# A change to a kernel

A Trainium2 kernel in raw Bass. Each change is traced through the code before it is run; then its result is given, and at the end why.

## The inputs

From the reference program:

~~~python
D_MODEL = 1024
BATCH = 1
SEQ = 128
DEPTH = 2
DEC_BATCH = 1
DEC_SEQ = 512
PAST_LEN = 128
GRID_W = 64
HEAD_DIM = 64
FNET_GROUPS = 8
FNET_GROUP_DIM = 64
FNET_WIDTH = FNET_GROUPS * FNET_GROUP_DIM
CONV_WIDTH = 512
CONV_K = 31
ATTN_HEADS = 8
ATTN_KV_HEADS = 2
ATTN_GROUP = ATTN_HEADS // ATTN_KV_HEADS
ATTN_Q = ATTN_HEADS * HEAD_DIM
ATTN_KV = ATTN_KV_HEADS * HEAD_DIM
WIN_HEADS = 8
WIN_KV_HEADS = 2
WIN_GROUP = WIN_HEADS // WIN_KV_HEADS
WIN_Q = WIN_HEADS * HEAD_DIM
WIN_KV = WIN_KV_HEADS * HEAD_DIM
WINDOW = 128
Q_BLOCK = 128
ROPE_THETA = 10000.0
N_BRANCH = 4
IN_SIZES = (FNET_WIDTH, 2 * CONV_WIDTH, ATTN_Q, ATTN_KV, ATTN_KV, WIN_Q, WIN_KV, WIN_KV, N_BRANCH * D_MODEL)
IN_COLS = sum(IN_SIZES)
N_KEYS = 128
N_EXPERTS = N_KEYS * N_KEYS
PEER_HEADS = 8
PEER_QDIM = 256
PEER_HALF = PEER_QDIM // 2
PEER_TOPK = 16
PEER_CHUNK = 128
EPS = 1e-6
NEG_INF = -1e30
kernel_name = "hybrid_diffusion_prefix_peer_step"
~~~

The reference program's inputs, by name, type and shape:

~~~text
x_prompt: float32 [1, 128, 1024]
x_sample: float32 [1, 512, 1024]
cache_attn_k: float32 [1, 2, 128, 2, 64]
cache_attn_v: float32 [1, 2, 128, 2, 64]
cache_win_k: float32 [1, 2, 128, 2, 64]
cache_win_v: float32 [1, 2, 128, 2, 64]
c: float32 [1, 1024]
c_ctx: float32 [1024]
norm1_g: float32 [2, 1024]
norm2_g: float32 [2, 1024]
w_ada: float32 [2, 1024, 6144]
b_ada: float32 [2, 6144]
w_in: float32 [2, 1024, 7168]
b_gate: float32 [2, 4, 1024]
w_fourier_out: float32 [2, 512, 1024]
conv_dw: float32 [2, 31, 512]
conv_b: float32 [2, 512]
conv_ln_g: float32 [2, 512]
conv_ln_b: float32 [2, 512]
w_conv_out: float32 [2, 512, 1024]
q_norm_g: float32 [2, 64]
k_norm_g: float32 [2, 64]
w_attn_out: float32 [2, 512, 1024]
win_sink: float32 [2, 8]
w_win_out: float32 [2, 512, 1024]
w_out: float32 [2, 1024, 1024]
w_peer_q: float32 [2, 1024, 2048]
peer_subkeys: float32 [2, 2, 128, 128]
peer_u: float32 [2, 16384, 1024]
peer_v: float32 [2, 16384, 1024]
final_norm_g: float32 [1024]
~~~

## The kernel

This version passes the check below. Parts that the changes do not touch are left out, as marked.

~~~python
from contextlib import ExitStack
import numpy as np
import concourse.bass as bass
from concourse import mybir
F32 = mybir.dt.float32
I32 = mybir.dt.int32
U32 = mybir.dt.uint32
ALU = mybir.AluOpType
ACT = mybir.ActivationFunctionType
AX = mybir.AxisListType
P = 128
D = 1024
DEPTH = 2
KD = D // P
TILES = 5
TOK = TILES * P
LAT = TOK - P
HALF = TOK // 2
HEADS, KVH, HD = 8, 2, 64
GROUP = HEADS // KVH
UNITS = 2 * HEADS
TAPS = 31
PAD = TAPS // 2
CONV = 512
CJ = CONV // P
SPAN = P + 2 * PAD + LAT
CPAD = SPAN + 2 * PAD
EXPERTS = 16384
PH = 8
TOPK = 16
SLOTS = PH * TOPK
EPS = 1e-6
SCALE = HD ** -0.5
NEG = -1e30 / SCALE
N_MOD, N_CP, N_QP, N_MG, N_OP, N_PQ = 24, 4, 8, 32, 4, 8
AT_CP = N_MOD
AT_QP = AT_CP + N_CP
AT_MG = AT_QP + N_QP
AT_OP = AT_MG + N_MG
AT_PQ = AT_OP + N_OP
LOADS = AT_PQ + N_PQ
WS = 4
SLOT_W = 2048
ROW = 2 * D
RING = 10
NG = 4
GROUPS = SLOTS // NG
N_GROUPS = TILES * GROUPS
PE_G = NG - 1
DIAGS = 2 * PE_G
PP = {}
_o = 0
for _n, _w in (("n1", KD), ("n2", KD), ("bada", 48), ("bg", 32), ("cw", CJ * TAPS), ("cb", CJ), ("lg", CJ), ("lb", CJ)):
    PP[_n] = (_o, _w)
    _o += _w
PPW = _o
class Sig:
    def __init__(self, sem, per, first):
        self.sem, self.per, self.first = sem, per, first
    def at(self, layer, n):
        return layer * self.per + (n + self.first)
class Small:
    def __init__(self, a):
        self.hs = a[:, 0:256]
        self.cand = a[:, 256:512]
        self.EQ = a[:, 512:1024].rearrange("p (c k a) -> p c k a", c=2, k=TOPK)
        self.sv = a[:, 1024:1056].rearrange("p (c k) -> p c k", c=2)
        self.si = a[:, 1056:1088].bitcast(U32).rearrange("p (c k) -> p c k", c=2)
# ... lines 69 to 75 left out
SMALL = 1264
def program(nc, ws, cst, tabs, masks, ppd, cvec, rowd, fing, skd, kcd, vcd, tables, xin,
            y_out, nk_out):
    with ExitStack() as ctx:
        def sb(name, shape, dt=F32):
            return ctx.enter_context(nc.sbuf_tensor(name, shape, dt))
        def sig(name, per=1, first=0):
            return Sig(ctx.enter_context(nc.semaphore(name)), per, first)
        x = sb("x", [P, TILES, D])
        hT = sb("hT", [P, KD, TOK])
        A = sb("A", [P, 2560 + 1792 + 6400])
        Fin = A[:, 0:2560].rearrange("p (t n) -> p t n", t=TILES)
        V = A[:, 2560:4352].rearrange("p (b n) -> p b n", b=7)
        TM = A[:, 4352:10752].rearrange("p (t n) -> p t n", t=TILES)
        SC = A[:, 0:10240].rearrange("p (t h k) -> p t h k", t=TILES, h=UNITS)
        M = sb("M", [P, TILES * D])
        convh = M[:, 0:CJ * CPAD].rearrange("p (j n) -> p j n", j=CJ)
        SQ = M[:, 0:CJ * SPAN].rearrange("p (j n) -> p j n", j=CJ)
        G = M[:, 2880:4160].rearrange("p (c n) -> p c n", c=2)
        RSTD = M[:, 4192:4192 + SPAN]
        Pb = [M[:, i * 640:(i + 1) * 640] for i in range(2)]
        PT = [M[:, 1280 + i * 640:1280 + (i + 1) * 640] for i in range(2)]
        MK = M[:, 2560:3584]
        QO = M[:, 3584:4608]
        mT = M[:, :].rearrange("p (k n) -> p k n", k=KD)
        h2 = M[:, :].rearrange("p (t n) -> p t n", t=TILES)
        B = sb("B", [P, 10240 + WS * SLOT_W])
        BR = B[:, 0:10240].rearrange("p (b j n) -> p b j n", b=4, j=CJ)
        YC = B[:, 5120:5120 + CJ * SPAN].rearrange("p (j n) -> p j n", j=CJ)
        Wt = [B[:, 10240 + s * SLOT_W:10240 + (s + 1) * SLOT_W] for s in range(WS)]
        XS = [B[:, 0:1024], B[:, 1024:2048]]
        JX = B[:, 3584:4608]
        AR = B[:, 0:6 * 256]
        QS = [B[:, 2048 + i * 640:2048 + (i + 1) * 640] for i in range(2)]
        R = sb("R", [P, 5376])
        ring = [B[:, i * ROW:(i + 1) * ROW] for i in range(RING - 1)] + [R[:, 0:ROW]]
        CS = R[:, 0:4096].rearrange("p (c t n) -> p c t n", c=2, t=4)
        C1, S1 = R[:, 4096:4224], R[:, 4224:4352]
        qT = R[0:64, 0:2048].rearrange("p (u n) -> p u n", u=UNITS)
        kTa = R[0:64, 2048:3584].rearrange("p (v n) -> p v n", v=KVH)
        kTw = R[0:64, 3584:5376].rearrange("p (v n) -> p v n", v=KVH)
        nrm = [R[:, 4400 + i * 50:4450 + i * 50] for i in range(3)]
        grow = R[:, 0:4096].rearrange("p (v s n) -> p v s n", v=2, s=2)
        EI = R[:, 4096:4096 + TILES * SLOTS].bitcast(I32)
        GT = R[:, 4736:4736 + TILES * SLOTS]
        T = sb("T", [P, 640])
        QN = [T[:, 0:512], M[:, 4608:5120]]
        SG = [TM[:, 0, 0:640], TM[:, 0, 640:1280]]
        PR = TM[:, 1, 0:640]
        hf = hT[:, :, :].rearrange("p k n -> p (k n)")
        acc = [hf[:, 0:1024], hf[:, 1024:2048]]
        early, steady = Small(R[:, 0:SMALL]), Small(hf[:, 2048:2048 + SMALL])
        diag = [hf[:, 3840 + i * P:3840 + (i + 1) * P] for i in range(DIAGS)]
        dots, gel = T[:, 0:2 * SLOTS], T[:, 2 * SLOTS:4 * SLOTS]
        cs = sb("cs", [P, 4, P])
        ident, onesD, BC, BSn = [cs[:, i, :] for i in range(4)]
# ... lines 132 to 137 left out
        skT = sb("skT", [P, 2, P])
        wgt = skT[:, :, :].rearrange("p c n -> p (c n)")
        adaT = sb("adaT", [P, 48, 2])
        aff = sb("aff", [P, 2, 4, KD])
        s1 = sb("s1", [P, 4 * TILES])
        sm = sb("sm", [P, 8, 2])
        ps = ctx.enter_context(nc.psum_tensor("ps", [P, 8, 512], F32))
# ... lines 145 to 196 left out
        ot_ev = sig("ot_ev", TILES, 1)
        rw_dg = sig("rw_dg", 8)
        rw_ps = sig("rw_ps", 8)
        rw_ev = sig("rw_ev", 8, 2)
        mg_g = sig("mg_g", N_MG)
        mg_sg = sig("mg_sg", N_MG)
        mg_ev = sig("mg_ev", N_MG, 2)
        mg_m = sig("mg_m", KD)
        op_ps = sig("op_ps", TILES - 1)
        op_x = sig("op_x", TILES)
        h2_ps = sig("h2_ps", TILES)
        h2_ev = sig("h2_ev", TILES)
        sk_in = sig("sk_in", 16)
        pq_ps = sig("pq_ps", UNITS // 2)
        pq_q = sig("pq_q", UNITS)
        pq_sp = sig("pq_sp", UNITS)
        pq_s = sig("pq_s", UNITS, 2)
        ei_ok = sig("ei_ok", TILES * PH)
        got = [sig(f"got{b}", 16 * N_GROUPS * NG // RING) for b in range(RING)]
        g_exp = sig("g_exp", TILES)
        u_done = sig("u_done", N_GROUPS)
        u_act = sig("u_act", N_GROUPS)
        wgt_ok = sig("wgt_ok", N_GROUPS)
        diag_ok = sig("diag_ok", N_GROUPS * PE_G)
        dve_used = sig("dve_used", N_GROUPS)
        pe_used = sig("pe_used", N_GROUPS * PE_G, DIAGS)
        tile_done = sig("tile_done", TILES)
        early_ok = sig("early_ok", 1)
        nk_done = sig("nk_done", 16 * 4)
        f_g = sig("f_g")
        f_ss = sig("f_ss")
        f_sq = sig("f_sq")
        f_y = sig("f_y")
        out_done = sig("out_done")
        block = ctx.enter_context(nc.Block())
        @block.sync
        def _(sp):
            for dst, src in ((x[:, :, :], xin.rearrange("(t p) n -> p t n", p=P)),
                             (cs[:, :, :], cst[:, 0:512].rearrange("p (c n) -> p c n", c=4)),
                             (rope[:, :, :, :], cst[:, 512:1024].rearrange("p (c t n) -> p c t n", c=2, t=4)),
                             (io[:, :], cst[:, 1024:1024 + 2 * TOPK + DEPTH]),
                             (pp[:, :, :], ppd.rearrange("p (l n) -> p l n", l=DEPTH)),
                             (cT[:, :, 0:2], cvec.rearrange("p (k s) -> p k s", k=KD)),
                             (row[:, :, :], rowd.partition_broadcast(P))):
                sp.dma_start(dst, src).then_inc(cst_in.sem, 16)
            for l in range(0, DEPTH):
                sp.wait_ge(layer_done.sem, layer_done.at(l, 0))
                sp.dma_start(R[:, 0:4352], tabs[:, :]).then_inc(tab_in.sem, 16)
                sp.dma_start(skT[:, :, :], skd[bass.ds(l * P, P), :].rearrange("p (c n) -> p c n", c=2))\
                    .then_inc(sk_in.sem, 16)
                def load(n, s, width):
                    sp.wait_ge(w_used.sem, w_used.at(l, n + 1 - WS))
                    sp.dma_start(Wt[s][:, 0:width], ws[bass.ds((l * LOADS + n) * P, P), 0:width])\
                        .then_inc(w_in[s].sem, 16)
                for q in range(0, AT_MG // WS):
                    for s in range(WS):
                        load(q * WS + s, s, SLOT_W)
                sp.wait_ge(fo_ops.sem, fo_ops.at(l, CJ))
                sp.wait_ge(ln_o.sem, ln_o.at(l, 1))
                sp.dma_start(MK, masks[:, :]).then_inc(kv_in.sem, 16)
                sp.dma_start(kTa[:, :, 4 * P:5 * P], kcd[bass.ds(l * 2 * HD, HD), :]
                             .rearrange("p (v n) -> p v n", v=KVH)).then_inc(kv_in.sem, 16)
                sp.dma_start(kTw[:, :, 6 * P:7 * P], kcd[bass.ds(l * 2 * HD + HD, HD), :]
                             .rearrange("p (v n) -> p v n", v=KVH)).then_inc(kv_in.sem, 16)
                sp.dma_start(V[:, 6, :], vcd[bass.ds(l * P, P), :]).then_inc(kv_in.sem, 16)
                sp.wait_ge(kq_ok.sem, kq_ok.at(l, 1))
                for i, src in enumerate((TM[:, 0, 512:640], V[:, 0, 0:128], TM[:, 0, 1152:1280], V[:, 0, 128:256])):
                    sp.dma_start(nk_out[bass.ds((l + i * DEPTH) * P, P), :], src).then_inc(nk_done.sem, 16)
                for q in range(AT_MG // WS, AT_OP // WS):
                    for s in range(WS):
                        load(q * WS + s, s, 12 * P)
                for q in range(AT_OP // WS, LOADS // WS):
                    for s in range(WS):
                        load(q * WS + s, s, SLOT_W)
            sp.wait_ge(layer_done.sem, DEPTH + 1)
            sp.dma_start(R[:, 0:D], fing.partition_broadcast(P)).then_inc(f_g.sem, 16)
            sp.wait_ge(f_y.sem, TILES)
            sp.dma_start(y_out.rearrange("(t p) n -> p t n", p=P), h2).then_inc(out_done.sem, 16)
            sp.wait_ge(out_done.sem, 16)
            sp.wait_ge(nk_done.sem, 64 * DEPTH)
        @block.gpsimd
        def _(pool):
            for l in range(0, DEPTH):
                pool.wait_ge(layer_done.sem, layer_done.at(l, 0))
                pool.memset(convh, 0.0)
                pool.memset(V[:, 5, :], 0.0).then_inc(pads.sem, 1)
                pool.wait_ge(fo_ops.sem, fo_ops.at(l, CJ))
                pool.memset(kTw[:, :, 5 * P:6 * P], 0.0).then_inc(pads.sem, 1)
                def queries(n):
                    flat = A[:, 4352:10752]
                    pool.tensor_copy(QN[0], flat[:, bass.ds(n * 1280 + 640, 512)])
                    pool.tensor_copy(QN[1], flat[:, bass.ds(n * 1280, 512)]).then_inc(qs_ok.sem, 1)
                pool.wait_ge(kq_ok.sem, kq_ok.at(l, 1))
                pool.wait_ge(ln_n.sem, ln_n.at(l, 1))
                queries(0)
                for n in range(1, TILES):
                    pool.wait_ge(qt_ps.sem, qt_ps.at(l, n))
                    queries(n)
                pool.wait_ge(pq_s.sem, pq_s.at(l, UNITS))
                for n in range(N_GROUPS * NG):
                    if n % TOPK == 0:
                        pool.wait_ge(ei_ok.sem, ei_ok.at(l, n // TOPK + 1))
                    if n >= RING:
                        g, i = divmod(n - RING, NG)
                        if i == 0:
                            pool.wait_ge(dve_used.sem, dve_used.at(l, g + 1))
                        else:
                            pool.wait_ge(pe_used.sem, pe_used.at(l, g * PE_G + i))
                    if n == RING - 1:
                        pool.wait_ge(early_ok.sem, early_ok.at(l, 1))
                    pool.indirect_dma_start(
                        out=ring[n % RING], out_offset=None, in_=tables[:, :],
                        in_offset=bass.IndirectOffsetOnAxis(ap=EI[:, n:n + 1], axis=0),
                    ).then_inc(got[n % RING].sem, 16)
        @block.tensor
        def _(pe):
            def arrived(l, n, s):
                pe.wait_ge(w_in[s].sem, w_in[s].at(l, (n + 1) * 16))
            def norm_transposes(l, first):
                for t in range(TILES):
                    bk = 4 + (t % 2) * 2
                    pe.wait_ge(n_xs.sem, n_xs.at(l, first + t + 1))
                    if t >= 2:
                        pe.wait_ge(n_ht.sem, n_ht.at(l, first + t - 1))
                    for k in range(KD):
                        last = pe.transpose(ps[:, bk + k // 4, (k % 4) * P:(k % 4 + 1) * P], XS[t % 2][:, k * P:(k + 1) * P], ident)
                    last.then_inc(n_tp.sem, 1)
            pe.sem_inc(w_used.sem, WS)
            pe.wait_ge(silu_c.sem, 1)
            pe.wait_ge(c_pad.sem, 1)
            psm = ps[:, :, :].rearrange("p b n -> p (b n)")
            for l in range(0, DEPTH):
# ... lines 329 to 358 left out
                for q in range(0, N_QP // WS):
                    for s in range(WS):
                        arrived(l, q + AT_QP // WS, s)
                        for t in range(TILES):
                            g = s * TILES + t
                            pe.wait_ge(qp_ev.sem, qp_ev.at(l, q * WS * TILES + g + 1 - 4))
                            for k in range(KD):
                                last = pe.matmul(ps[:, g % 4, 0:256], hT[:, k, t * P:(t + 1) * P],
                                                 Wt[s][:, k * 256:(k + 1) * 256], start=(k == 0), stop=(k == KD - 1))
                            last.then_inc(qp_ps.sem if t < TILES - 1 else w_used.sem, 1)
                pe.wait_ge(qp_ev.sem, qp_ev.at(l, N_QP * TILES))
                pe.wait_ge(tab_in.sem, tab_in.at(l, 16))
                h = SPAN // 2
                def channel_means(src, bank0):
                    for bank in range(2):
                        for j in range(CJ):
                            last = pe.matmul(ps[:, bank0 + bank, 0:h], onesD, src[:, j, bank * h:(bank + 1) * h],
                                             start=(j == 0), stop=(j == CJ - 1))
                    return last
                pe.wait_ge(cv_y.sem, cv_y.at(l, 1))
                channel_means(YC, 2).then_inc(ln_mp.sem, 1)
# ... lines 380 to 404 left out
                def attention(n, t):
# ... lines 406 to 430 left out
                    def transpose_part(u, i):
                        split = dve_blocks(t, u)
                        bank, o = (4, i) if i < split else (5, i - split)
                        return pe.transpose(ps[:, bank, o * P:(o + 1) * P], Pb[u % 2][:, i * P:(i + 1) * P], ident)
                    def value_part(u, i):
                        c = (u % HEADS) // GROUP * HD + windowed(u) * P
                        if t is None:
                            values = V[:, 0, c:c + HD]
                        elif not windowed(u):
                            values = V[:, (1, 2, 3, 4, 6)[i], c:c + HD]
                        elif i < 3:
                            values = A[:, 2560:4352][:, bass.ds((t + i) * 256 + c, HD)]
                        else:
                            values = V[:, 6, c:c + HD]
                        return pe.matmul(ps[:, 6 + u % 2, 0:HD], PT[u % 2][:, i * P:(i + 1) * P], values,
                                         start=(i == 0), stop=(i == blocks(t, u) - 1))
                    def transposes_and_values(u):
# ... lines 448 to 452 left out
                        pe.wait_ge(a_pd.sem, a_pd.at(l, u0 + u))
                        if nt and u < 2:
                            pe.wait_ge(ot_ev.sem, ot_ev.at(l, n))
                        if nv:
# ... lines 457 to 474 left out
                    last.then_inc(ot_ps.sem, 1)
                attention(0, None)
                pe.wait_ge(kv_in.sem, kv_in.at(l, 64))
                pe.wait_ge(pads.sem, pads.at(l, 2))
# ... lines 479 to 528 left out
                for q in range(0, N_PQ // WS):
                    def key_scores(i):
                        hp = q * 8 + i
                        pe.wait_ge(pq_q.sem, pq_q.at(l, hp + 1))
                        pe.wait_ge(pq_s.sem, pq_s.at(l, hp - 1))
                        for t in range(TILES):
                            last = pe.matmul(ps[:, (i % 2) * 2 + t // 4, (t % 4) * P:(t % 4 + 1) * P],
                                             QS[i % 2][:, t * P:(t + 1) * P], skT[:, i % 2, :], start=True, stop=True)
                        last.then_inc(pq_sp.sem, 1)
                    for i in range(8):
                        s = i // 2
                        if i % 2 == 0:
                            arrived(l, q + AT_PQ // WS, s)
                        for b in range(2):
                            for k in range(KD):
                                c = k * 256 + (i % 2) * P
                                last = pe.matmul(ps[:, 4 + (i % 2) * 2 + b, 0:HALF], Wt[s][:, c:c + P],
                                                 hT[:, k, b * HALF:(b + 1) * HALF], start=(k == 0), stop=(k == KD - 1))
                        last.then_inc(w_used.sem if i % 2 else pq_ps.sem, 1)
                        if i:
                            key_scores(i - 1)
                    key_scores(7)
                for g in range(N_GROUPS):
                    t, gt = divmod(g, GROUPS)
                    bk = 4 + (t % 2) * 2
                    if gt == 0 and t >= 2:
                        pe.wait_ge(tile_done.sem, tile_done.at(l, t - 1))
                    for i in range(1, NG):
                        p = g * PE_G + i - 1
                        v_row = ring[(g * NG + i) % RING][:, D:ROW]
                        pe.wait_ge(diag_ok.sem, diag_ok.at(l, p + 1))
                        for c in range(2):
                            mm = pe.matmul(ps[:, bk + c, :], diag[p % DIAGS], v_row[:, c * 512:(c + 1) * 512],
                                           start=(gt == 0 and i == 1), stop=(gt == GROUPS - 1 and i == NG - 1))
                        mm.then_inc(pe_used.sem, 1)
        @block.scalar
        def _(act):
            def norm(l, first, kind):
                n = first // TILES + 1
                act.wait_ge(n_ssq.sem, n_ssq.at(l, n))
                act.activation(s1[:, TILES:2 * TILES], s1[:, 0:TILES], ACT.Sqrt).then_inc(n_sq.sem, 1)
                for t in range(TILES):
                    bk = 4 + (t % 2) * 2
                    act.wait_ge(n_tp.sem, n_tp.at(l, first + t + 1))
                    for k in range(KD):
                        last = act.activation(hT[:, k, t * P:(t + 1) * P], ps[:, bk + k // 4, (k % 4) * P:(k % 4 + 1) * P],
                                              ACT.Identity, bias=aff[:, min(t, 1), 2 * kind + 1, k:k + 1],
                                              scale=aff[:, min(t, 1), 2 * kind, k:k + 1])
                    last.then_inc(n_ht.sem, 1)
            act.sem_inc(qp_ev.sem, 4)
            act.sem_inc(fo_g.sem, 1)
            act.sem_inc(fo_o.sem, 1)
# ... lines 581 to 586 left out
            for l in range(0, DEPTH):
                ppl = pp[:, :, :].rearrange("p l n -> p (l n)")
                def par(name, i):
                    return ppl[:, bass.ds(l * PPW + (PP[name][0] + i), 1)]
                act.wait_ge(aff_ok.sem, aff_ok.at(l, 1))
                norm(l, 0, 0)
# ... lines 593 to 599 left out
                for c in range(N_QP):
                    for t in range(TILES):
                        g = c * TILES + t
                        if t < TILES - 1:
                            act.wait_ge(qp_ps.sem, qp_ps.at(l, c * (TILES - 1) + t + 1))
                        else:
                            act.wait_ge(w_used.sem, w_used.at(l, AT_QP + c + 1))
                        src = ps[:, g % 4, 0:256]
# ... lines 608 to 613 left out
                        elif c == 5:
                            last = act.copy(V[:, t, :], src)
                        else:
                            last = act.copy(Fin[:, t, (c - 6) * 256:(c - 5) * 256], src)
                        last.then_inc(qp_ev.sem, 1)
# ... lines 619 to 646 left out
                for t in range(TILES):
                    blk = 5 if t == 0 else t - 1
                    act.copy(kTa[:, :, blk * P:(blk + 1) * P], ps[0:HD, t, 0:256].rearrange("p (v n) -> p v n", v=2))
                    last = act.copy(kTw[:, :, t * P:(t + 1) * P], ps[0:HD, t, 256:512].rearrange("p (v n) -> p v n", v=2))
                last.then_inc(kt_ev.sem, 1)
                def attention(n, t):
# ... lines 653 to 655 left out
                    def exps(u):
# ... lines 657 to 661 left out
                        if nb == 5:
                            src = ps[:, bk:bk + 2, 0:HALF]
                            dst = Pb[e].rearrange("p (i n) -> p i n", i=2)
                        else:
                            src, dst = ps[:, bk, 0:nb * P], Pb[e][:, 0:nb * P]
                        if windowed(u):
# ... lines 668 to 670 left out
                    def pt_copy(u):
                        nb, split = blocks(t, u), dve_blocks(t, u)
                        if nb == split:
                            act.sem_inc(a_pa.sem, 1)
                            return
                        act.wait_ge(a_t.sem, a_t.at(l, u0 + u + 1))
                        if u >= 2:
                            act.wait_ge(a_o.sem, a_o.at(l, u0 + u - 1))
                        act.copy(PT[u % 2][:, split * P:nb * P], ps[:, 5, 0:(nb - split) * P]).then_inc(a_pa.sem, 1)
# ... lines 680 to 687 left out
                    act.copy(brf[:, 0:4, bass.ds(n * P, P)], ps[:, 5, :].rearrange("p (j n) -> p j n", n=P))\
                        .then_inc(ot_ev.sem, 1)
                attention(0, None)
                for t in range(0, TILES - 1):
                    attention(t + 1, t)
# ... lines 693 to 708 left out
                for q in range(0, UNITS // 2):
                    for i in range(2):
                        if i == 0:
                            act.wait_ge(pq_ps.sem, pq_ps.at(l, q + 1))
                        else:
                            act.wait_ge(w_used.sem, w_used.at(l, q + (AT_PQ + 1)))
                        act.wait_ge(pq_s.sem, pq_s.at(l, q * 2 + i - 1))
                        act.copy(QS[i].rearrange("p (b n) -> p b n", b=2), ps[:, 4 + 2 * i:6 + 2 * i, 0:HALF])\
                            .then_inc(pq_q.sem, 1)
                for g in range(N_GROUPS):
                    t, gt = divmod(g, GROUPS)
                    if gt == 0:
                        act.wait_ge(ei_ok.sem, ei_ok.at(l, (t + 1) * PH))
                        gates = GT[:, t * SLOTS:(t + 1) * SLOTS]
                        act.activation(gates, gates, ACT.Exp).then_inc(g_exp.sem, 1)
                    c = g * NG % (2 * SLOTS)
                    act.wait_ge(u_done.sem, u_done.at(l, g + 1))
                    act.activation(gel[:, c:c + NG], dots[:, c:c + NG], ACT.Gelu_apprx_tanh).then_inc(u_act.sem, 1)
                    act.wait_ge(wgt_ok.sem, wgt_ok.at(l, g + 1))
                    for i in range(1, NG):
                        p = g * PE_G + i - 1
                        act.wait_ge(pe_used.sem, pe_used.at(l, p + 1 - DIAGS))
                        act.activation(diag[p % DIAGS], ident, ACT.Copy, scale=wgt[:, c + i:c + i + 1]).then_inc(diag_ok.sem, 1)
            act.wait_ge(f_ss.sem, 1)
            act.activation(s1[:, TILES:2 * TILES], s1[:, 0:TILES], ACT.Sqrt).then_inc(f_sq.sem, 1)
        @block.vector
        def _(v):
            def square_sum(t):
                return v.scalar_tensor_tensor(out=JX, in0=x[:, t, :], scalar=1.0, in1=x[:, t, :], op0=ALU.mult, op1=ALU.mult,
                                              accum_out=s1[:, 2 * TILES + t:2 * TILES + t + 1])
            def inverse_roots(ssq, sq, at_sq):
                v.drain()
                v.tensor_scalar(out=s1[:, 0:TILES], in0=s1[:, 2 * TILES:3 * TILES], scalar1=1.0 / D, scalar2=EPS,
                                op0=ALU.mult, op1=ALU.add).then_inc(ssq.sem, 1)
                v.wait_ge(sq.sem, at_sq)
                v.reciprocal(s1[:, 3 * TILES:4 * TILES], s1[:, TILES:2 * TILES])
                v.drain()
            def norm(l, first):
                inverse_roots(n_ssq, n_sq, n_sq.at(l, first // TILES + 1))
                for t in range(TILES):
                    if t >= 2:
                        v.wait_ge(n_tp.sem, n_tp.at(l, first + t - 1))
                    v.tensor_scalar(out=XS[t % 2], in0=x[:, t, :], scalar1=s1[:, 3 * TILES + t:3 * TILES + t + 1], scalar2=None,
                                    op0=ALU.mult).then_inc(n_xs.sem, 1)
            xf = x[:, :, :].rearrange("p t n -> p (t n)")
# ... lines 754 to 758 left out
            v.sem_inc(pq_s.sem, 2)
            v.sem_inc(pe_used.sem, DIAGS)
            v.wait_ge(cst_in.sem, 7 * 16)
            v.sem_inc(layer_done.sem, 1)
            for l in range(0, DEPTH):
                ppl = pp[:, :, :].rearrange("p l n -> p (l n)")
                rowl = row[:, :, :].rearrange("p l n -> p (l n)")
                def par(name, i=0, n=1):
                    return ppl[:, bass.ds(l * PPW + (PP[name][0] + i), n)]
                def rowp(o, n):
                    return rowl[:, bass.ds(l * (2 * HD + HEADS) + o, n)]
                v.wait_ge(w_used.sem, w_used.at(l, N_MOD))
                v.tensor_copy(AR.rearrange("p (b n) -> p b n", b=3), ps[:, 0:3, :]).then_inc(mod_ev.sem, 1)
# ... lines 772 to 774 left out
                for m in range(2 * N_MOD // WS):
                    src = ps[:, 4 + m // 4, (m % 4) * P:(m % 4 + 1) * P].rearrange("p (s c) -> p s c", s=WS)[:, :, 0:2]
                    v.tensor_tensor(out=ad5[:, m // 2, m % 2], in0=src,
                                    in1=bada[:, m // 2, m % 2].unsqueeze(2).broadcast_to([P, WS, 2]), op=ALU.add)
                v.drain()
                for kind in range(2):
                    gain = par(("n1", "n2")[kind], 0, KD)
                    for s in range(2):
                        v.scalar_tensor_tensor(out=aff[:, s, 2 * kind, :], in0=adaT[:, (1 + 3 * kind) * KD:(2 + 3 * kind) * KD, s],
                                               scalar=1.0, in1=gain, op0=ALU.add, op1=ALU.mult)
                        v.tensor_copy(aff[:, s, 2 * kind + 1, :], adaT[:, 3 * kind * KD:(3 * kind + 1) * KD, s])
                v.tensor_scalar(out=nsink[:, :], in0=rowp(2 * HD, HEADS), scalar1=-1.0, scalar2=None, op0=ALU.mult)\
                    .then_inc(aff_ok.sem, 1)
                for t in range(TILES):
# ... lines 789 to 799 left out
                for j in range(CJ):
                    v.tensor_scalar(out=YC[:, j, :], in0=convh[:, j, 0:SPAN], scalar1=par("cw", j * TAPS),
                                    scalar2=par("cb", j), op0=ALU.mult, op1=ALU.add)
                chf = M[:, 0:CJ * CPAD]
                for k in range(1, TAPS):
                    v.drain()
                    for j in range(CJ):
                        v.scalar_tensor_tensor(out=YC[:, j, :], in0=chf[:, bass.ds(k + j * CPAD, SPAN)],
                                               scalar=ppl[:, bass.ds(l * PPW + k + (PP["cw"][0] + j * TAPS), 1)],
                                               in1=YC[:, j, :], op0=ALU.mult, op1=ALU.add)
                v.drain().then_inc(cv_y.sem, 1)
                v.wait_ge(qp_ev.sem, qp_ev.at(l, 5 * TILES))
                tmf = A[:, 4352:10752]
                NH = HEADS + KVH
                def heads_of(t, lo=0, hi=NH):
                    return tmf[:, bass.ds(t * 1280 + lo * HD, (hi - lo) * HD)].rearrange("p (h d) -> p h d", d=HD)
                for t in range(TILES):
                    sq = T[:, :].rearrange("p (h d) -> p h d", d=HD)
                    v.tensor_tensor(out=sq, in0=heads_of(t), in1=heads_of(t), op=ALU.mult)
                    v.drain()
                    v.tensor_reduce(out=nrm[2][:, t * NH:(t + 1) * NH], in_=sq, axis=AX.X, op=ALU.add)
                    v.drain()
                v.tensor_scalar(out=nrm[0], in0=nrm[2], scalar1=1.0 / HD, scalar2=EPS, op0=ALU.mult, op1=ALU.add)\
                    .then_inc(kq_s.sem, 1)
                v.wait_ge(kq_r.sem, kq_r.at(l, 1))
# ... lines 825 to 858 left out
                v.tensor_scalar(out=RSTD.rearrange("p (b n) -> p b n", b=2), in0=ps[:, 2:4, 0:h], scalar1=EPS, scalar2=None,
                                op0=ALU.add).then_inc(ln_v.sem, 1)
                v.wait_ge(ln_sr.sem, ln_sr.at(l, 1))
                v.reciprocal(RSTD, RSTD)
# ... lines 863 to 866 left out
                def attention(n, t):
# ... lines 868 to 900 left out
                    def out(u):
                        v.wait_ge(a_o.sem, a_o.at(l, u0 + u + 1))
                        v.tensor_scalar(out=QO[:, u * HD:(u + 1) * HD], in0=ps[:, 6 + u % 2, 0:HD],
                                        scalar1=sm[:, 4, u % 2:u % 2 + 1], scalar2=None, op0=ALU.mult).then_inc(a_on.sem, 1)
                    for u in range(UNITS + 2):
                        if u < UNITS:
# ... lines 907 to 925 left out
                for j in range(0, KD):
                    for b in range(4):
# ... lines 928 to 930 left out
                        dst = mf[:, bass.ds(j * TOK, TOK)]
                        to = dst if b == 0 else PR
                        v.tensor_tensor(out=to.rearrange("p (b n) -> p b n", b=2), in0=ps[:, bk:bk + 2, 0:HALF],
                                        in1=SG[b % 2].rearrange("p (b n) -> p b n", b=2), op=ALU.mult).then_inc(mg_ev.sem, 1)
                        v.drain()
                        if b:
                            v.tensor_tensor(out=dst, in0=dst, in1=PR, op=ALU.add)
                            last = v.drain()
                    last.then_inc(mg_m.sem, 1)
                for t in range(TILES):
                    bk = (t % 4) * 2
                    if t < TILES - 1:
                        v.wait_ge(op_ps.sem, op_ps.at(l, t + 1))
                    else:
                        v.wait_ge(w_used.sem, w_used.at(l, AT_PQ))
                    v.tensor_tensor(out=JX.rearrange("p (b n) -> p b n", b=2), in0=ps[:, bk:bk + 2, :],
                                    in1=grow[:, 0, min(t, 1), :].rearrange("p (b n) -> p b n", b=2), op=ALU.mult).then_inc(op_x.sem, 1)
                    v.drain()
                    v.tensor_tensor(out=x[:, t, :], in0=x[:, t, :], in1=JX, op=ALU.add)
                    v.drain()
                    square_sum(t)
# ... lines 952 to 970 left out
                def half_tops(w, t, h):
                    v.tensor_copy(w.hs, A[:, bass.ds(t * (UNITS * P) + h * (2 * P), 2 * P)])
                    v.drain()
                    top16([w.hs[:, 0:P], w.hs[:, P:2 * P]], [w.sv[:, c, :] for c in range(2)], [w.si[:, c, :] for c in range(2)])
                def pair_tops(w, t, h):
                    v.tensor_copy(w.sf, w.si)
                    v.tensor_tensor(out=w.cand.rearrange("p (a b) -> p a b", a=TOPK),
                                    in0=w.sv[:, 0, :].unsqueeze(2).broadcast_to([P, TOPK, TOPK]),
                                    in1=w.sv[:, 1, :].unsqueeze(1).broadcast_to([P, TOPK, TOPK]), op=ALU.add)
                    v.drain()
                    top16([w.cand], [w.tv], [w.ti])
                full = [P, 2, TOPK, TOPK]
                def places(w, t, h):
                    v.tensor_scalar(out=GT[:, bass.ds(t * SLOTS + h * TOPK, TOPK)], in0=w.tv, scalar1=w.tv[:, 0:1], scalar2=None,
                                    op0=ALU.subtract)
                    v.tensor_scalar(out=w.pu[:, 0, :], in0=w.ti, scalar1=TOPK * (TOPK - 1), scalar2=None, op0=ALU.bitwise_and)
                    v.tensor_scalar(out=w.pu[:, 1, :], in0=w.ti, scalar1=TOPK - 1, scalar2=None, op0=ALU.bitwise_and)
                    v.drain()
                    v.tensor_copy(w.pf, w.pu)
                    v.drain()
                    v.tensor_tensor(out=w.EQ, in0=w.pf.unsqueeze(3).broadcast_to(full),
                                    in1=io[:, 0:2 * TOPK].rearrange("p (c a) -> p c a", c=2).unsqueeze(2).broadcast_to(full),
                                    op=ALU.is_equal)
                    v.drain()
                def numbers(w, t, h):
                    v.tensor_tensor(out=w.EQ, in0=w.EQ, in1=w.sf.unsqueeze(2).broadcast_to(full), op=ALU.mult)
                    v.drain()
                    v.tensor_reduce(out=w.ef, in_=w.EQ, axis=AX.X, op=ALU.add)
                    v.drain()
                    v.scalar_tensor_tensor(out=w.er, in0=w.ef[:, 0, :], scalar=float(P), in1=w.ef[:, 1, :], op0=ALU.mult, op1=ALU.add)
                    v.drain()
                    v.tensor_scalar(out=EI[:, bass.ds(t * SLOTS + h * TOPK, TOPK)], in0=w.er,
                                    scalar1=io[:, bass.ds(l + 2 * TOPK, 1)], scalar2=None, op0=ALU.add)
                    v.drain().then_inc(ei_ok.sem, 1)
                parts = (half_tops, pair_tops, places, numbers)
                v.wait_ge(nk_done.sem, nk_done.at(l, 64))
                scf = A[:, 0:10240].rearrange("p (t n) -> p t n", t=TILES)
                for h in range(0, PH):
                    for i in range(2):
                        hp = h * 2 + i
                        v.wait_ge(pq_sp.sem, pq_sp.at(l, hp + 1))
                        v.tensor_copy(scf[:, 0:4, bass.ds(hp * P, P)], ps[:, 2 * i, :].rearrange("p (t n) -> p t n", n=P))
                        v.tensor_copy(scf[:, 4, bass.ds(hp * P, P)], ps[:, 2 * i + 1, 0:P]).then_inc(pq_s.sem, 1)
                    v.drain()
                    for part in parts:
                        part(early, 0, h)
                v.drain().then_inc(early_ok.sem, 1)
                def group_products(g):
                    for n in range(g * NG, (g + 1) * NG):
                        u_row = ring[n % RING][:, 0:D]
                        v.wait_ge(got[n % RING].sem, got[n % RING].at(l, (n // RING + 1) * 16))
                        v.scalar_tensor_tensor(out=u_row, in0=u_row, scalar=1.0, in1=h2[:, n // SLOTS, :], op0=ALU.mult,
                                               op1=ALU.mult, accum_out=dots[:, n % (2 * SLOTS):n % (2 * SLOTS) + 1])
                    v.drain().then_inc(u_done.sem, 1)
                def gates(t):
                    v.wait_ge(g_exp.sem, g_exp.at(l, t + 1))
                    e3 = GT[:, t * SLOTS:(t + 1) * SLOTS].rearrange("p (h k) -> p h k", h=PH)
                    v.tensor_reduce(out=s1[:, 0:8], in_=e3, axis=AX.X, op=ALU.add)
                    v.drain()
                    v.reciprocal(s1[:, 8:16], s1[:, 0:8])
                    v.drain()
                    v.tensor_tensor(out=e3, in0=e3, in1=s1[:, 8:16].unsqueeze(2).broadcast_to([P, PH, TOPK]), op=ALU.mult)
                    v.drain()
                def weights(g):
                    c = g * NG % (2 * SLOTS)
                    v.wait_ge(u_act.sem, u_act.at(l, g + 1))
                    v.tensor_tensor(out=wgt[:, c:c + NG], in0=gel[:, c:c + NG], in1=GT[:, g * NG:(g + 1) * NG], op=ALU.mult)
                    v.drain().then_inc(wgt_ok.sem, 1)
                def group_sums(g):
                    c = g * NG % (2 * SLOTS)
                    a, v_row = acc[g // GROUPS % 2], ring[g * NG % RING][:, D:ROW]
                    if g % GROUPS == 0:
                        last = v.tensor_scalar(out=a, in0=v_row, scalar1=wgt[:, c:c + 1], scalar2=None, op0=ALU.mult)
                    else:
                        v.wait_ge(dve_used.sem, dve_used.at(l, g))
                        last = v.scalar_tensor_tensor(out=a, in0=v_row, scalar=wgt[:, c:c + 1], in1=a, op0=ALU.mult, op1=ALU.add)
                    last.then_inc(dve_used.sem, 1)
                def residual(t, s):
                    a = acc[t % 2]
                    v.drain()
                    v.wait_ge(pe_used.sem, pe_used.at(l, (t + 1) * GROUPS * PE_G))
                    a2 = a.rearrange("p (b n) -> p b n", b=2)
                    v.tensor_tensor(out=a2, in0=a2, in1=ps[:, 4 + (t % 2) * 2:6 + (t % 2) * 2, :], op=ALU.add)
                    v.drain()
                    v.tensor_tensor(out=a, in0=a, in1=grow[:, 1, s, :], op=ALU.mult)
                    v.drain()
                    xt = x[:, t, :]
                    v.tensor_tensor(out=xt, in0=xt, in1=a, op=ALU.add)
                    v.drain().then_inc(tile_done.sem, 1)
                for g in range(N_GROUPS):
                    t, gt = divmod(g, GROUPS)
                    group_products(g)
                    if g:
                        group_sums(g - 1)
                    if gt == 0:
                        gates(t)
                    weights(g)
                    if gt == 1 and t:
                        residual(t - 1, min(t - 1, 1))
                    if t + 1 < TILES:
                        parts[gt % NG](steady, t + 1, gt // NG)
                group_sums(N_GROUPS - 1)
                residual(TILES - 1, 1)
                v.drain().then_inc(layer_done.sem, 1)
# ... lines 1075 to 1082 left out
def windowed(u):
    return u < HEADS
def blocks(t, u):
    return 1 if t is None else 4 if windowed(u) else 5
def dve_blocks(t, u):
    return (blocks(t, u) + 1) // 2
def shape_constants():
    f8 = np.float64
    eye = np.eye(P, dtype=np.float32)
    ones = np.full((P, P), 1.0 / CONV, np.float32)
    def dft(n):
        a = 2 * np.pi * ((np.arange(n)[:, None] * np.arange(n)[None, :]) % n).astype(f8) / n
        return np.cos(a) / np.sqrt(n), np.sin(a) / np.sqrt(n)
    c64, s64 = dft(HD)
    z = np.zeros((HD, HD))
# ... lines 1098 to 1101 left out
    pos = np.arange(LAT)
    ang = np.concatenate([(pos // 64).astype(np.float32)[:, None] * inv, (pos % 64).astype(np.float32)[:, None] * inv], -1)
    c, s = np.cos(ang), np.sin(ang)
    cc, ss = np.concatenate([c, c], -1), np.concatenate([-s, s], -1)
# ... lines 1106 to 1110 left out
    tab = tab.astype(np.float32)
    q, k = np.arange(P)[:, None], np.arange(P)[None, :]
    lo, up, no = np.where(k >= q, 0, NEG), np.where(k <= q, 0, NEG), np.full((P, P), NEG)
    mask = np.concatenate([m for t in range(4) for m in (no if t == 0 else lo, no if t == 3 else up)], 1).astype(np.float32)
    return cst, tab, mask
def kernel(**inp):
    import concourse.bacc as bacc
    from concourse.bass_utils import run_bass_kernel_spmd as run
    g = {k: np.asarray(v) for k, v in inp.items()}
    def cols(w, width=256):
        d, k, n = w.shape
        return w.reshape(d, k // P, P, n // width, width).transpose(0, 3, 2, 1, 4).reshape(d, n // width, P, -1)
    w_in = g["w_in"]
    f, c_a, c_g, aq, ak, av, wq, wk, wv, gl = np.split(
# ... lines 1125 to 1134 left out
    def pt(a):
        return a.reshape(DEPTH, -1, P).transpose(2, 0, 1)
    cw = g["conv_dw"].reshape(DEPTH, TAPS, CJ, P).transpose(3, 0, 2, 1).reshape(P, DEPTH, -1)
    ppd = np.concatenate([pt(g["norm1_g"]), pt(g["norm2_g"]), pt(g["b_ada"]), pt(g["b_gate"].reshape(DEPTH, -1)), cw,
# ... lines 1139 to 1145 left out
    cst, tab, mask = shape_constants()
    tables = np.concatenate([g["peer_u"], g["peer_v"]], 2).reshape(-1, ROW)
    arrays = dict(ws=ws, cst=cst, tabs=tab, masks=mask, ppd=ppd, cvec=cvec, rowd=rowd, fing=g["final_norm_g"], skd=skd,
                  kcd=kcd, vcd=vcd, tables=tables, xin=xin)
    arrays = {k: np.ascontiguousarray(a) for k, a in arrays.items()}
    nc = bacc.Bacc("TRN2", target_bir_lowering=False, num_devices=1)
    args = [nc.dram_tensor(k, a.shape, F32, kind="ExternalInput").ap() for k, a in arrays.items()]
    y = nc.dram_tensor("y", (TOK, D), F32, kind="ExternalOutput").ap()
    nk = nc.dram_tensor("nk", (4 * DEPTH * P, P), F32, kind="ExternalOutput").ap()
# ... lines 1155 to 1159 left out
~~~

## The check

Each version is built for the chip and then run in the instruction-level simulator with its race detector on. The run must end, and the outputs must be finite and agree with the reference within bounds. A version can fail by a data race, a semaphore race, a deadlock, NaN or inf, wrong values, a read of memory that it has not written, or a refusal by the build. The simulator fills memory that was never written with NaN and refuses most reads of bytes that still belong to an earlier tile. The race detector takes semaphore waits and drains, with what follows from them, as order. Queue order serves between TensorE's matmuls and transposes, except in the row-tile case below; on another engine it does not order a compute instruction's write after an earlier compute instruction's read, whatever the distance. It also counts as data races, when nothing orders them, two engines on one PSUM bank and 32-partition quadrant, reads included; two matmuls from different row tiles of one tiling mode into one bank and quadrant; and two Pool instructions in which different Q7 cores both read or both write the same 16 partitions, the cores being counted from each operand's start partition. A wait on an engine's compute instruction covers its earlier compute instructions. Most reads of SBUF or PSUM bytes last written under another tensor's name are refused, padding included.

## Change 1, to the kernel above

~~~diff
--- before.py
+++ after.py
@@ -46,8 +46,24 @@
 NG = 4
 GROUPS = SLOTS // NG
 N_GROUPS = TILES * GROUPS
-PE_G = NG - 1
-DIAGS = 2 * PE_G
+PE_G = 3
+DVE_G = NG - PE_G
+DIAGS = 6
+def rows_in_ring():
+    homes, before, free, last = [], [], list(range(RING)), {}
+    for n in range(N_GROUPS * NG):
+        if n % SLOTS == 6 * NG:
+            free.insert(0, RING + n // SLOTS)
+        s = free.pop(0)
+        homes.append(s)
+        before.append(last.get(s))
+        last[s] = n
+        free.append(s)
+    return homes, before
+HOME, BEFORE = rows_in_ring()
+HOMES = RING + TILES
+TURN = [HOME[:n].count(HOME[n]) for n in range(N_GROUPS * NG)]
+TURNS = [HOME.count(s) for s in range(HOMES)]
 PP = {}
 _o = 0
 for _n, _w in (("n1", KD), ("n2", KD), ("bada", 48), ("bg", 32), ("cw", CJ * TAPS), ("cb", CJ), ("lg", CJ), ("lb", CJ)):
@@ -108,7 +124,8 @@
         AR = B[:, 0:6 * 256]
         QS = [B[:, 2048 + i * 640:2048 + (i + 1) * 640] for i in range(2)]
         R = sb("R", [P, 5376])
-        ring = [B[:, i * ROW:(i + 1) * ROW] for i in range(RING - 1)] + [R[:, 0:ROW]]
+        ring = [B[:, i * ROW:(i + 1) * ROW] for i in range(RING - 1)] + [R[:, 0:ROW]] \
+            + [A[:, t * ROW:(t + 1) * ROW] for t in range(TILES)]
         CS = R[:, 0:4096].rearrange("p (c t n) -> p c t n", c=2, t=4)
         C1, S1 = R[:, 4096:4224], R[:, 4224:4352]
         qT = R[0:64, 0:2048].rearrange("p (u n) -> p u n", u=UNITS)
@@ -212,13 +229,13 @@
         pq_sp = sig("pq_sp", UNITS)
         pq_s = sig("pq_s", UNITS, 2)
         ei_ok = sig("ei_ok", TILES * PH)
-        got = [sig(f"got{b}", 16 * N_GROUPS * NG // RING) for b in range(RING)]
+        got = [sig(f"got{b}", 16 * TURNS[b]) for b in range(HOMES)]
         g_exp = sig("g_exp", TILES)
         u_done = sig("u_done", N_GROUPS)
         u_act = sig("u_act", N_GROUPS)
         wgt_ok = sig("wgt_ok", N_GROUPS)
         diag_ok = sig("diag_ok", N_GROUPS * PE_G)
-        dve_used = sig("dve_used", N_GROUPS)
+        dve_used = sig("dve_used", N_GROUPS * DVE_G)
         pe_used = sig("pe_used", N_GROUPS * PE_G, DIAGS)
         tile_done = sig("tile_done", TILES)
         early_ok = sig("early_ok", 1)
@@ -296,18 +313,20 @@
                 for n in range(N_GROUPS * NG):
                     if n % TOPK == 0:
                         pool.wait_ge(ei_ok.sem, ei_ok.at(l, n // TOPK + 1))
-                    if n >= RING:
-                        g, i = divmod(n - RING, NG)
-                        if i == 0:
-                            pool.wait_ge(dve_used.sem, dve_used.at(l, g + 1))
+                    if BEFORE[n] is not None:
+                        g, i = divmod(BEFORE[n], NG)
+                        if i < PE_G:
+                            pool.wait_ge(pe_used.sem, pe_used.at(l, g * PE_G + i + 1))
                         else:
-                            pool.wait_ge(pe_used.sem, pe_used.at(l, g * PE_G + i))
-                    if n == RING - 1:
+                            pool.wait_ge(dve_used.sem, dve_used.at(l, g * DVE_G + i - PE_G + 1))
+                    if HOME[n] == RING - 1 and BEFORE[n] is None:
                         pool.wait_ge(early_ok.sem, early_ok.at(l, 1))
+                    if HOME[n] >= RING and BEFORE[n] is None:
+                        pool.wait_ge(ei_ok.sem, ei_ok.at(l, (HOME[n] - RING + 1) * PH))
                     pool.indirect_dma_start(
-                        out=ring[n % RING], out_offset=None, in_=tables[:, :],
+                        out=ring[HOME[n]], out_offset=None, in_=tables[:, :],
                         in_offset=bass.IndirectOffsetOnAxis(ap=EI[:, n:n + 1], axis=0),
-                    ).then_inc(got[n % RING].sem, 16)
+                    ).then_inc(got[HOME[n]].sem, 16)
         @block.tensor
         def _(pe):
             def arrived(l, n, s):
@@ -553,13 +572,13 @@
                     bk = 4 + (t % 2) * 2
                     if gt == 0 and t >= 2:
                         pe.wait_ge(tile_done.sem, tile_done.at(l, t - 1))
-                    for i in range(1, NG):
-                        p = g * PE_G + i - 1
-                        v_row = ring[(g * NG + i) % RING][:, D:ROW]
+                    for i in range(PE_G):
+                        p = g * PE_G + i
+                        v_row = ring[HOME[g * NG + i]][:, D:ROW]
                         pe.wait_ge(diag_ok.sem, diag_ok.at(l, p + 1))
                         for c in range(2):
                             mm = pe.matmul(ps[:, bk + c, :], diag[p % DIAGS], v_row[:, c * 512:(c + 1) * 512],
-                                           start=(gt == 0 and i == 1), stop=(gt == GROUPS - 1 and i == NG - 1))
+                                           start=(gt == 0 and i == 0), stop=(gt == GROUPS - 1 and i == PE_G - 1))
                         mm.then_inc(pe_used.sem, 1)
         @block.scalar
         def _(act):
@@ -725,8 +744,8 @@
                     act.wait_ge(u_done.sem, u_done.at(l, g + 1))
                     act.activation(gel[:, c:c + NG], dots[:, c:c + NG], ACT.Gelu_apprx_tanh).then_inc(u_act.sem, 1)
                     act.wait_ge(wgt_ok.sem, wgt_ok.at(l, g + 1))
-                    for i in range(1, NG):
-                        p = g * PE_G + i - 1
+                    for i in range(PE_G):
+                        p = g * PE_G + i
                         act.wait_ge(pe_used.sem, pe_used.at(l, p + 1 - DIAGS))
                         act.activation(diag[p % DIAGS], ident, ACT.Copy, scale=wgt[:, c + i:c + i + 1]).then_inc(diag_ok.sem, 1)
             act.wait_ge(f_ss.sem, 1)
@@ -1017,8 +1036,8 @@
                 v.drain().then_inc(early_ok.sem, 1)
                 def group_products(g):
                     for n in range(g * NG, (g + 1) * NG):
-                        u_row = ring[n % RING][:, 0:D]
-                        v.wait_ge(got[n % RING].sem, got[n % RING].at(l, (n // RING + 1) * 16))
+                        u_row = ring[HOME[n]][:, 0:D]
+                        v.wait_ge(got[HOME[n]].sem, got[HOME[n]].at(l, (TURN[n] + 1) * 16))
                         v.scalar_tensor_tensor(out=u_row, in0=u_row, scalar=1.0, in1=h2[:, n // SLOTS, :], op0=ALU.mult,
                                                op1=ALU.mult, accum_out=dots[:, n % (2 * SLOTS):n % (2 * SLOTS) + 1])
                     v.drain().then_inc(u_done.sem, 1)
@@ -1038,13 +1057,15 @@
                     v.drain().then_inc(wgt_ok.sem, 1)
                 def group_sums(g):
                     c = g * NG % (2 * SLOTS)
-                    a, v_row = acc[g // GROUPS % 2], ring[g * NG % RING][:, D:ROW]
-                    if g % GROUPS == 0:
-                        last = v.tensor_scalar(out=a, in0=v_row, scalar1=wgt[:, c:c + 1], scalar2=None, op0=ALU.mult)
-                    else:
-                        v.wait_ge(dve_used.sem, dve_used.at(l, g))
-                        last = v.scalar_tensor_tensor(out=a, in0=v_row, scalar=wgt[:, c:c + 1], in1=a, op0=ALU.mult, op1=ALU.add)
-                    last.then_inc(dve_used.sem, 1)
+                    a = acc[g // GROUPS % 2]
+                    for i in range(DVE_G):
+                        v_row, w = ring[HOME[g * NG + PE_G + i]][:, D:ROW], wgt[:, c + PE_G + i:c + PE_G + i + 1]
+                        if g % GROUPS == 0 and i == 0:
+                            last = v.tensor_scalar(out=a, in0=v_row, scalar1=w, scalar2=None, op0=ALU.mult)
+                        else:
+                            v.wait_ge(dve_used.sem, dve_used.at(l, g * DVE_G + i))
+                            last = v.scalar_tensor_tensor(out=a, in0=v_row, scalar=w, in1=a, op0=ALU.mult, op1=ALU.add)
+                        last.then_inc(dve_used.sem, 1)
                 def residual(t, s):
                     a = acc[t % 2]
                     v.drain()
~~~

### Trace

1. Hunks in order.
 - Constants: `PE_G` stays 3, `DVE_G` = 1, `DIAGS` stays 6. `rows_in_ring` yields `HOME` and `BEFORE`, then `HOMES` = 15, `TURN`, `TURNS`.
 - `ring`: five more slots of 2048 floats in `A`.
 - Signals: `got` grows to 15 semaphores with its own `per` each; `dve_used` per is 160*1.
 - Pool gather loop: reuse waits by `BEFORE`, `early_ok` wait by `HOME`, a new `ei_ok` wait for slots in `A`, new destination and semaphore.
 - PE loop: rows 0..2 instead of 1..3, start/stop flags moved; banks 4..7.
 - ACT loop: diagonals from weights 0..2.
 - `group_products`: slot, semaphore and count by `HOME`/`TURN`.
 - `group_sums`: DVE takes row 3, with `wgt` column c+3.

2. Slot table by hand. `free` starts 0..9; each turn pops the head and appends it. n=0..9 get homes 0..9 with `BEFORE` None; n=10 gets home 0, `BEFORE` 0. At n=24, `24 % 128 == 6 * NG`, so 10 is inserted in front and popped at once; `free` becomes 4,5,..,9,0,1,2,3,10. n=25 gets home 4, `BEFORE` 14. n=35 gets home 10, `BEFORE` 24. At n=152 home 11 enters, at 280 home 12, at 408 home 13, at 536 home 14. Each new home is first used exactly at n = 128t+24. No home is used by two rows between a pop and its next turn, and `n // SLOTS` never exceeds 4, so index 14 is the highest.

3. Bounds of the new slots. Slot 10+t is `A[:, t*2048:(t+1)*2048]`; the last ends at 10240 and `A` has 2560+1792+6400 = 10752. No new SBUF is allocated. The operand is a full-partition fp32 slice of width 2048, the same form as the slots in `B` and `R`.

4. Do the gathers overwrite scores still needed? Scores of tile t occupy `A[:, t*2048 ...]`: `half_tops` reads `bass.ds(t * (UNITS * P) + h * (2 * P), 2 * P)` with UNITS*P = 2048, so the last read of tile t ends at (t+1)*2048. Slot 10+t covers exactly tile t. The first use waits `ei_ok.at(l, (HOME[n] - RING + 1) * PH)`, i.e. 8 for t=0, 16 for t=1, 40 for t=4. `ei_ok` rises once per `numbers` call, by a drain that follows that head's `half_tops`; heads run 0..7 per tile in tile order. Count 8(t+1) therefore covers all reads of tile t's scores. While tile t's groups run, the scores being read are tile t+1's, and slot 11+t is not yet in use. All score writes by `scf` precede `early_ok` and all tile-0 `ei_ok` of head 7, so slot 10 at n=24 also follows them; later slots follow by the same vector order through drains.

5. Could other old contents of `A` still be in use? The cache output DMAs read `TM` and `V`; the vector waits `nk_done.at(l, 64)` before writing scores, so the pool inherits that order through `ei_ok`. `SG`, `PR` and `QN[0]`'s sources were read in attention and merge, all before the scores. What of the next layer? Pool's `memset(V[:, 5, :])` waits `layer_done`; that increment follows `residual(4)`, which waits all `pe_used` and follows the last `group_sums` and a drain. ACT's writes into `Fin`/`V` come after its `aff_ok` wait, produced by the vector in the new layer. SP's write of `V[:, 6]` waits `layer_done` too. The old gathers themselves were awaited by the vector through `got`. That covers the edge between layers.

6. Gather against PE readers. Pool: `i < PE_G` waits `pe_used.at(l, g * PE_G + i + 1)`. Row 4g+i is PE's p = 3g+i, and `mm.then_inc(pe_used.sem, 1)` makes the count p+1. n=10: BEFORE 0, g=0, i=0, value 1 plus first 6 = 7, reached after p=0. n=25: BEFORE 14, g=3, i=2, value 12; p=11. Last layer uses l*480 on top, and per is 480. These match. The U half was rewritten by the vector in `group_products(g)`; its drain gives `u_done`, then `u_act`, `wgt_ok`, `diag_ok`, PE and `pe_used`, so that write is ordered before the new gather as well.

7. Gather against the DVE reader. i=3: value g*1 + 3 - 3 + 1 = g+1. `group_sums(g)` posts its single increment as number g+1. n=13: BEFORE 3, value 1. Good for the middle: n=27 has home 6 and BEFORE 16 (i=0, PE); n=24+11+3 = 38 has BEFORE 27, g=6, i=3, value 7, posted by `group_sums(6)`.

8. Is there a cycle now that DVE's row is the last of the group? `group_sums(g)` runs in the vector's trip g+1, after `group_products(g+1)`, which needs rows to 4g+7. The tightest reuse of row 4g+3 is at distance 10, row 4g+13. Rows up to 4g+12 do not need it. PE's row 4g needs `weights(g)`, which needs rows to 4g+3; its reuse is at 4g+10. The new wait at n=128t+24, t>=1, needs `numbers` in group 32(t-1)+31, which needs rows to 128t-1, all issued earlier. For t=0 the count 8 comes before any group. `residual(t-1)` in group 32t+1 waits PE work on tile t-1 only, whose rows are already in; PE at tile t>=2 waits `tile_done` of t-1, given by `residual(t-2)` in group 32(t-1)+1. Nothing closes a loop.

9. `R` slot. `HOME[n] == RING - 1 and BEFORE[n] is None` is true only at n=9, the place of the old wait. Slot 9 is `R[:, 0:2048]`, over `early`'s 1264 floats; `early_ok` comes after a drain of its last use.

10. `got` counts. Vector waits `(TURN[n] + 1) * 16` plus l*16*TURNS. For n=25, home 4 had n=4 and 14 before, TURN 2, value 48: third gather. Can increments of two gathers mix on one semaphore? The next gather into a home waits for consumption of the earlier row, and consumption waits on `got`; between layers `layer_done` stands. So one gather per semaphore is in flight, as the Trainium skill's DMA page demands for a shared count. Semaphores rise by five; part of the list is left out, but the printed ones plus about fifty hidden lines are far from the 256 the skill gives.

11. PE and ACT arithmetic. ACT builds diag p from `wgt[:, c + i]`, PE multiplies the V half of row 4g+i, same p. `start` is at gt=0, i=0, the first matmul of the tile in each bank; `stop` at i=2 of gt=31. Diag reuse keeps `p + 1 - DIAGS` with first 6. PE has no own `got` wait, but `diag_ok` follows the vector's `got` waits for the whole group.

12. `group_sums`. w is `wgt[:, c+3:c+4]`, highest column 255 with c=252, inside 256. g=0: `tensor_scalar` initialises `acc[0]`, count 1. g=1: waits 1, then adds. g=32: initialises `acc[1]`. g=64 rewrites `acc[0]`, after `residual(0)` and its drains in group 33. Each accumulation waits count g, so the read of `a` follows the previous write. Weights were drained under `wgt_ok`. Rows 0..2 through PSUM and row 3 through `acc` are joined in `residual`, each row once. `w` here is a local name and hides nothing.

13. Hidden `top16`: its body is left out, but its printed arguments lie in `Small`'s areas (`hs`, `cand`), not in `A`. Most of the other omitted bodies belong to phases before the gathers, and the final norm comes after them.

14. Weighing. No count, bound or flag disagrees. The riskiest new access is the gather into `A[:, t*2048:...]` over tile t's scores; the wait `ei_ok.at(l, (HOME[n] - RING + 1) * PH)` closes it, and `layer_done` closes the far side. A remaining small doubt lies in the omitted lines and in semaphore numbers available to the builder. The forecast is a pass.

Verdict before the run: it passes the check (chance of passing: 91 in 100).

### Result

The version passed the check. It also gave the right result on a Trainium2 chip.

## Why change 1 passed

A near version failed with a data race:

~~~text
RaceCondition: Single-core race (core 0)
WRITE(A) without proper synchronization with prior op READ(A) which is DVE instruction #2209, but this WRITE is only synchronized with DVE instructions through #2208. The current op is SDMA packets on SWDGE queue 0 (qPoolDynamic) engines 0,1,2,3,4,5,6,7,8,9,10,11,12,13,14,15 (#384 on engine 0).
Prior Instruction I-25138 : DVE TensorCopy out=[dt.float32@hT_set+2048:[[5120, 128], [1, 256]]] in=[dt.float32@A_set+7936:[[10752, 128], [1, 256]]] 
[cut]
~~~

From that version to this one:

~~~diff
--- before.py
+++ after.py
@@ -53,5 +53,5 @@
     homes, before, free, last = [], [], list(range(RING)), {}
     for n in range(N_GROUPS * NG):
-        if n % SLOTS == 0:
+        if n % SLOTS == 6 * NG:
             free.insert(0, RING + n // SLOTS)
         s = free.pop(0)
@@ -320,6 +320,8 @@
                         else:
                             pool.wait_ge(dve_used.sem, dve_used.at(l, g * DVE_G + i - PE_G + 1))
-                    if HOME[n] == RING - 1 and BEFORE[n] is None or n == 0:
+                    if HOME[n] == RING - 1 and BEFORE[n] is None:
                         pool.wait_ge(early_ok.sem, early_ok.at(l, 1))
+                    if HOME[n] >= RING and BEFORE[n] is None:
+                        pool.wait_ge(ei_ok.sem, ei_ok.at(l, (HOME[n] - RING + 1) * PH))
                     pool.indirect_dma_start(
                         out=ring[HOME[n]], out_offset=None, in_=tables[:, :],
~~~

The weak place is the first gather into each slot in `A`, because slot 10+t lies exactly over tile t's scores. Now the slot enters at n = 128t+24, and the pool first waits `ei_ok.at(l, (HOME[n] - RING + 1) * PH)`, which all eight heads of tile t must meet.

The near version entered it at n = 128t. The message's read starts at 7936 = 3·2048 + 7·256, 256 wide: `half_tops(steady, 3, 7)`, issued in trip g = 92 after `weights(92)`. The gather is not named by row; n = 384 into slot 13 (`A[:, 6144:8192]`) is likely. Its own wait, `n // TOPK + 1` = 25, covers only head 0 of tile 3.

With 13 homes in use, row 383 reuses row 370 (group 92, i = 2), and that `pe_used` rests on `weights(92)`, before the read. With 11 and 12 homes, rows 127 and 255 waited on rows 116 and 243, whose signals came after the reads of trips 28 and 60, so slots 11 and 12 were ordered by accident of distance.

By the printed lines the later entry alone would also order slot 13: row 407 waits on row 394, group 98. That split is not run. The rule, that a gather's write over bytes the vector reads needs a wait covering the earlier read, comes from the message and the stated check.

The trace in hindsight. The forecast was right. Step 4 decided it: it matched each slot to its tile's scores and found count 8(t+1) enough. Step 2 found the entry at 128t+24 but did not weigh what the 24 rows of delay buy; step 14 credits the explicit wait alone. Step 13 rests on the unseen body of `top16`, and step 10 on unseen semaphore lines; the build and the run settle the doubt over semaphore numbers. The chip run also gave the right result.

To carry over. When gather slots are laid over data still being consumed, check for each slot's first use that a wait covers the last read of exactly those bytes; reuse waits on other slots may cover it for some tiles and stop doing so as the ring grows.
